# A change to a kernel

A Trainium2 kernel in Tile. Each change is traced through the code before it is run; then its result is given, and at the end why.

## The inputs

From the reference program:

~~~python
D_MODEL = 1024
BATCH = 1
SEQ = 512
DEPTH = 1
DEC_BATCH = 1
DEC_SEQ = 64
PAST_LEN = 512
CHUNK = 64
N_META = 16
RMS_EPS = 1e-6
SSD_HEADS = 16
SSD_HEAD_DIM = 64
SSD_GROUPS = 2
SSD_HPG = SSD_HEADS // SSD_GROUPS
SSD_STATE = 64
SSD_WIDTH = SSD_HEADS * SSD_HEAD_DIM
CONV_W = 4
CONV_DIM = SSD_WIDTH + 2 * SSD_GROUPS * SSD_STATE
S5_WIDTH = D_MODEL // 2
S5_GROUP_CH = 16
S5_GROUPS = S5_WIDTH // S5_GROUP_CH
S5_STATE = 64
SB_HEADS = 8
SB_HEAD_DIM = 64
SB_WIDTH = SB_HEADS * SB_HEAD_DIM
SB_BLOCK = 128
SB_SCALE = 1.0 / math.sqrt(SB_HEAD_DIM)
N_BRANCH = 3
D_FF = 4 * D_MODEL
OFF_Z = 0
OFF_XBC = OFF_Z + SSD_WIDTH
OFF_DT = OFF_XBC + CONV_DIM
OFF_U = OFF_DT + SSD_HEADS
OFF_Q = OFF_U + S5_WIDTH
OFF_K = OFF_Q + SB_WIDTH
OFF_V = OFF_K + SB_WIDTH
OFF_GATE = OFF_V + SB_WIDTH
IN_COLS = OFF_GATE + N_BRANCH * D_MODEL
kernel_name = 'hybrid_ssd_s5_stickbreak_stream_step'
~~~

The reference program's inputs, by name, type and shape:

~~~text
x_prompt: float32 [1, 512, 1024]
x_sample: float32 [1, 64, 1024]
cache_k: float32 [1, 1, 512, 8, 64]
cache_v: float32 [1, 1, 512, 8, 64]
state_conv: float32 [1, 1, 3, 1280]
state_ssd: float32 [1, 1, 2, 8, 64, 64]
state_s5_re: float32 [1, 1, 32, 64]
state_s5_im: float32 [1, 1, 32, 64]
meta_tokens: float32 [16, 1024]
norm_mix: float32 [1, 1024]
w_in: float32 [1, 1024, 7440]
conv_w: float32 [1, 4, 1280]
conv_b: float32 [1, 1280]
dt_bias: float32 [1, 16]
a_log: float32 [1, 16]
d_ssd: float32 [1, 16]
norm_ssd: float32 [1, 1024]
lam_re: float32 [1, 32, 64]
lam_im: float32 [1, 32, 64]
log_step: float32 [1, 32]
b_re: float32 [1, 32, 64, 16]
b_im: float32 [1, 32, 64, 16]
c_re: float32 [1, 32, 16, 64]
c_im: float32 [1, 32, 16, 64]
d_s5: float32 [1, 32, 16]
w_glu: float32 [1, 512, 2048]
q_norm: float32 [1, 64]
k_norm: float32 [1, 64]
w_lift_a: float32 [1, 1024, 1024]
w_lift_c: float32 [1, 512, 1024]
w_out: float32 [1, 1024, 1024]
norm_ffn: float32 [1, 1024]
w_up: float32 [1, 1024, 4096]
w_down: float32 [1, 4096, 1024]
~~~

## The kernel

This version passes the check below. Parts that the changes do not touch are left out, as marked.

~~~python
import math
from contextlib import ExitStack, nullcontext
import concourse.bass as bass
import concourse.tile as tile
from concourse import mybir
F32 = mybir.dt.float32
F32R = mybir.dt.float32r
BF16 = mybir.dt.bfloat16
I32 = mybir.dt.int32
AF = mybir.ActivationFunctionType
OP = mybir.AluOpType
PSUM = bass.MemoryType.PSUM
DRAM = bass.MemoryType.DRAM
TP, TS = 528, 64
T = TP + TS
NM = 16
TA = T - NM
H = T // 2
NB, NBS = TP // 8, TS // 8
NX = NB + 1 + NBS + 1
MB = NM // 8
NY = NX - 1 - MB
XW = 3 + TP + 3 + TS
CW = XW - 3
EPS = 1e-6
PI_A, PI_B, PI_C = 3.140625, 9.67502593994140625e-4, 1.5099579909783765e-7
LN2_A, LN2_B = 0.693359375, -2.12194440e-4
MAGIC = 12582912.0
# ... lines 29 to 34 stand in the diff
def _fields(d, spec):
    o = 0
    for n, w in spec:
        d[n] = (o, w)
        o += w
    return o
NA = _fields(PA, [("norm_mix", 8), ("norm_ffn", 8), ("norm_ssd", 8), ("conv_w", 40), ("conv_b", 10),
                  ("d_ssd", 8), ("q_norm", 1), ("k_norm", 1), ("dt_bias", 16), ("a_log", 16),
# ... lines 43 to 45 left out
CST = {}
NC_ = _fields(CST, [("ident", 128), ("tri", 128), ("blk", 128), ("msk", 128), ("msk_s", 64), ("eye2", 16)])
# ... lines 48 to 59 left out
OUTS = {"y_out": (8, 128, TA), "k_out": (4, 128, T), "v_out": (4, 128, T), "conv_out": (128, 10, 6),
        "ssd_out": (2, 128, 512), "s5_out": (128, 4, 16)}
def pack(x):
    import numpy as np
    f = np.ascontiguousarray
    xc = np.concatenate([x["meta_tokens"], x["x_prompt"][0], x["x_sample"][0]], axis=0)
    out = {"xT": f(xc.T).reshape(8, 128, T)}
# ... lines 67 to 97 left out
    st = lambda v: v.reshape(16, 128).T
    gc = lambda v: v.reshape(16, 128, 16).transpose(1, 0, 2).reshape(128, 256)
    dp = np.zeros((8, 16, 32, 16), w_in.dtype)
# ... lines 101 to 124 left out
def unpack(r):
# ... lines 126 to 132 left out
    s5 = r["s5_out"].transpose(1, 2, 0).reshape(4, 1, 1, 32, 64)
# ... lines 134 to 137 left out
def body(tc, io):
    nc = tc.nc
    V, S, G, PE, SP = nc.vector, nc.scalar, nc.gpsimd, nc.tensor, nc.sync
    def pool(name, bufs, **kw):
        return tc.tile_pool(name=name, bufs=bufs, **kw)
    with ExitStack() as ctx:
        const = ctx.enter_context(pool("const", 1))
        keep = ctx.enter_context(pool("keep", 1))
        wraw = ctx.enter_context(pool("wraw", 3))
        wspl = ctx.enter_context(pool("wspl", SPLITS))
        ev = ctx.enter_context(pool("ev", 2))
        dram = ctx.enter_context(pool("dram", 1, space=DRAM))
        psd = ctx.enter_context(pool("psd", 3, space=PSUM))
        psz = ctx.enter_context(pool("psz", 1, space=PSUM))
        psg = ctx.enter_context(pool("psg", 3, space=PSUM))
        pa = const.tile([128, NA], F32, name="pa")
        SP.dma_start(pa, io["pa"])
        A = lambda n, i=0, w=1: pa[:, PA[n][0] + i:PA[n][0] + i + w]
# ... lines 156 to 158 left out
        C = lambda n: cst[:, CST[n][0]:CST[n][0] + CST[n][1]]
# ... lines 160 to 162 left out
        one, eps = col[:, 0:1], col[:, 1:2]
        ones = const.tile([128, 128], F32, name="ones")
# ... lines 165 to 168 left out
        def tt(e, o, a, b, op):
            e.tensor_tensor(o, a, b, op=op)
# ... lines 171 to 188 left out
        def rstd_of(p, ss, size, out, n, tag):
            l = p.tile([128, 296], F32, name=tag + "l", tag=tag + "l")[:, :n]
            S.activation(l, ss, AF.Ln, scale=1.0 / size, bias=eps)
            S.activation(out, l, AF.Exp, scale=-0.5)
            V.scalar_tensor_tensor(l, ss, size * EPS, out, op0=OP.add, op1=OP.mult)
            tt(V, l, l, out, OP.mult)
            V.scalar_tensor_tensor(out, l, -3.0 * size, out, op0=OP.add, op1=OP.mult)
        def sigmoid(a, out, scale=1.0):
# ... lines 197 to 219 left out
        def load(i):
            if i < len(UNITS) and i not in loaded:
                w = wraw.tile([128, 1024], F32, name="w_raw", tag="w_raw")
                with (urgent() if i > 2 else nullcontext()):
                    SP.dma_start(w, io["wts"][i])
# ... lines 225 to 245 left out
        def mm3(ps, wh, wl, kt, xh, xl, cols, base=0, start=True, stop=True):
            for k in range(kt):
                c = slice((base + k) * 128, (base + k + 1) * 128)
                PE.matmul(ps, wh[:, c], xh[:, k, cols], start=start and k == 0, stop=False)
                PE.matmul(ps, wh[:, c], xl[:, k, cols], start=False, stop=False)
                PE.matmul(ps, wl[:, c], xh[:, k, cols], start=False, stop=stop and k == kt - 1)
        halves = [slice(0, H), slice(H, T)]
# ... lines 253 to 265 stand in the diff
                ahead(i)
            if weave:
                pss = [psd.tile([128, 512], F32, name="ps_d", tag="d") for _ in parts]
                for k in range(kt):
                    for ps, cols in zip(pss, parts):
                        mm3(ps[:, :cols.stop - cols.start], w[0], w[1], 1, xh[:, k:k + 1], xl[:, k:k + 1], cols,
                            base=base + k, start=k == 0, stop=k == kt - 1)
                for ps, cols in zip(pss, parts):
                    evac(cols, ps[:, :cols.stop - cols.start])
                return w
            for cols in parts:
                n = cols.stop - cols.start
                ps = psd.tile([128, 512], F32, name="ps_d", tag="d")
# ... lines 279 to 294 stand in the diff
        n1 = tc.alloc_tile_pool(name="n1", bufs=1)
        hu = n1.tile([128, 8, T], F32R, name="hu")
        hv = n1.tile([128, 8, T], F32R, name="hv")
        xt = n1.tile([128, 8, T], F32, name="xt")
        pb = s5p.tile([128, NBP], F32, name="pb")
        load(0)
        for k in range(8):
            SP.dma_start(xt[:, k, :], io["xT"][k])
        load(1)
        SP.dma_start(pb, io["pb"])
        SP.dma_start(cst, io["cst"])
        prepare(0)
        ps = psz.tile([128, 1024], F32, name="ps_w", tag="z")
        for _ in range(WARM):
            PE.matmul(ps[:, 0:128], ones, ones, start=True, stop=True)
        sqs = []
        rstd = n1.tile([128, T], F32, name="rstd")
        for k in range(8):
            x, g = xt[:, k, :], gm[:, k:k + 1]
            V.tensor_scalar(hu[:, k, :], x, g, None, op0=OP.mult)
            V.scalar_tensor_tensor(hv[:, k, :], x, g, hu[:, k, :].bitcast(F32), op0=OP.mult, op1=OP.subtract)
            sq = rstd if k == 7 else n1.tile([128, T], F32, name="nsq", tag="nsq%d" % (0, 1, 2, 1, 2, 1, 2)[k])
            S.activation(sq, x, AF.Square)
            if 0 < k < 5:
                tt(G, sqs[0], sqs[0], sq, OP.add)
            else:
                sqs.append(sq)
        norm_end(ev, sqs, rstd, halves)
        ident = C("ident")
        identb = const.tile([128, 128], BF16, name="identb")
        V.tensor_copy(identb, ident)
# ... lines 326 to 328 left out
        V.tensor_copy(blkr, C("blk"))
# ... lines 330 to 333 left out
        sg = const.tile([128, 8], F32, name="sg")
# ... lines 335 to 345 left out
        z_scr = dram.tile([8, 128, T], F32, name="z_scr")
        kd_scr = dram.tile([512, 15 * 16], F32, name="kd_scr")
        yb_scr = dram.tile([512, 8 * NY], F32, name="yb_scr")
        ya_scr = dram.tile([8, 128, T], F32, name="ya_scr")
# ... lines 350 to 352 left out
        dtr = keep.tile([32, T], F32, name="dtr", tag="dtr")
        conv_o = keep.tile([128, 10, 6], F32, name="conv_o", tag="conv_o")
# ... lines 355 to 360 left out
        def etile(n, tag, w=T, dt=F32):
            return ev.tile([128, 608], dt, name=n, tag=tag, bufs=BUFS[tag])[:, :w]
# ... lines 363 to 379 left out
        def do_qk(name, m, g, dst, parts):
            qs = etile("qs", "ea")
            sq = etile("qsq", "eb")
            sh = etile("qsh", "eb", dt=F32R)
            sl = etile("qsl", "ec", dt=F32R)
            rq = etile("rq", "ec")
            def evac(cols, ps):
# ... lines 387 to 390 left out
                pn = psg.tile([128, 512], F32, name="ps_q", tag="g")
# ... lines 392 to 442 left out
        done = {}
        s5v = {}
        late = {}
        def s5_parts():
            sp = s5p
            B = lambda n: pb[:, PB[n][0]:PB[n][0] + PB[n][1]]
# ... lines 449 to 464 left out
            sn, cs = new("sn"), new("cs")
# ... lines 466 to 508 left out
            for n in (1, 2, 4):
                sh = [128, n, 16]
# ... lines 511 to 528 left out
            em_r = new("em_r", [128, 16, NX])
            em_i = new("em_i", [128, 16, NX])
# ... lines 531 to 535 left out
            while e < NB:
                n = min(e, NB - e, 8)
                sh = [128, 16, n]
# ... lines 539 to 550 left out
            for cd, cc in ((cd_r, v16("c_re")), (cd_i, cni)):
                G.memset(cd, 0.0)
                for gl in range(2):
                    pp = slice(64 * gl, 64 * gl + 64)
# ... lines 555 to 557 left out
        def s5():
            for _ in range(9):
                yield
            B, v16, r8, pr, pi, bb_r, bb_i, em_r, em_i, cni, cd_r, cd_i = (
                s5v[n] for n in "B v16 r8 pr pi bb_r bb_i em_r em_i cni cd_r cd_i".split())
            sp = tc.alloc_tile_pool(name="s5", bufs=1)
# ... lines 564 to 584 left out
            fs = lambda x: x.rearrange("p s c -> p (s c)")
            for q in range(8):
                ba_r = sp.tile([128, 2, 8, 16], F32, name="ba_r", tag="ba_r%d" % (q % 2))
                ba_i = sp.tile([128, 2, 8, 16], F32, name="ba_i", tag="ba_i%d" % (q % 2))
                for t in range(2):
                    sh = [128, 8, 16]
# ... lines 591 to 596 left out
                for t in range(2):
                    tq = 2 * q + t
                    for j, (ba, cd) in enumerate(((ba_r, cd_r), (ba_i, cd_i))):
                        PE.transpose(ps[:, 256 * j + 128 * t:256 * j + 128 * t + 128], fs(ba[:, t]), ident)
                        PE.matmul(psk[:, 32 * tq:32 * tq + 32], fs(ba[:, t]), fs(cd[:, tq]), start=j == 0, stop=j == 1,
                                  skip_group_check=True)
# ... lines 603 to 616 left out
                er, ei = em_r[:, ts, :], em_i[:, ts, :]
                m = [sp.tile([128, 2, NX], F32, name="mo%d" % j, tag="mo%d" % j) for j in range(4)]
# ... lines 619 to 623 left out
                tt(G, d_i[:, ts, :], m[2], m[3], OP.subtract)
                yield
            tt(V, kd, psk, B("d_pat"), OP.add)
            kds = kd_scr[:, :]
            SP.dma_start(kds[:, 0:112].rearrange("(p r) c -> p r c", r=4),
                         zero[:, 0:112].unsqueeze(1).to_broadcast([128, 4, 112]))
# ... lines 630 to 635 left out
            yy = new("yy", [128, 2, 16 * NX])
# ... lines 637 to 639 left out
            yield
            x_r = sp.tile([128, 16, NX], F32, name="x_r", tag="d_r")
            x_i = sp.tile([128, 16, NX], F32, name="x_i", tag="d_i")
            tt(V, fl(x_r), fl(em_r), yy[:, 0, :], OP.mult)
            tt(V, fl(x_i), fl(em_r), yy[:, 1, :], OP.mult)
            tt(V, yy[:, 1, :], fl(em_i), yy[:, 1, :], OP.mult)
            tt(V, yy[:, 0, :], fl(em_i), yy[:, 0, :], OP.mult)
            tt(G, fl(x_r), fl(x_r), yy[:, 1, :], OP.subtract)
            tt(G, fl(x_i), fl(x_i), yy[:, 0, :], OP.add)
            so = new("so", [128, 4, 16])
            for j, (xx, c) in enumerate(((x_r, NB), (x_i, NB), (x_r, NX - 1), (x_i, NX - 1))):
                G.tensor_copy(so[:, j, :], xx[:, :, c])
# ... lines 652 to 661 stand in the diff
                tz = sp.tile([128, 4, 128], F32, name="tz", tag="tz%d" % (it % 2))
                for s in range(8):
                    SP.dma_start(tz[16 * s:16 * s + 16, :, :], kv[:, gs, (7 - s) * 16:(7 - s) * 16 + 128])
                oc = sp.tile([128, 4, 8, 16], F32, name="oc", tag="oc%d" % (it % 2))
                od = sp.tile([128, 4, 8, 16], F32, name="od", tag="od")
                sh = [128, 4, 8, 16]
                for e, o, j in ((V, oc, 0), (G, od, 1)):
                    tt(e, o, p2[j][:, gl, :, t0:t0 + 4].rearrange("p s t -> p t s").unsqueeze(3).to_broadcast(sh),
                       cc[:, j].rearrange("p (h t c) -> p h t c", h=2, c=16)[:, gl, t0:t0 + 4].unsqueeze(2)
                       .to_broadcast(sh), OP.mult)
                tt(V, oc, oc, od, OP.add)
                yield
                ps = psg.tile([128, 512], F32, name="ps_y5", tag="g")
                for j in range(4):
# ... lines 676 to 682 stand in the diff
                c0 = 2.0 * math.sqrt(2.0 / math.pi)
                sq = sp.tile([128, 4 * NY], F32, name="gsq", tag="gsq")
                S.activation(sq, ps[:, :4 * NY], AF.Square)
                V.scalar_tensor_tensor(sq, sq, 1.0 / 0.044715, ps[:, :4 * NY], op0=OP.add, op1=OP.mult)
                sigmoid(sq, sq, 0.044715 * c0)
                tt(V, yv, pv, sq.rearrange("p (g b) -> p g b", b=NY), OP.mult)
                yield
            yo = yb_scr[:, :].rearrange("(g c) (s b) -> s c g b", c=16, b=NY)
            for s in range(8):
                SP.dma_start(yo[s], y_sb[16 * s:16 * s + 16, :, :])
            sp.release()
# ... lines 694 to 699 stand in the diff
                x = lp.tile([128, 608], F32, name="ybl", tag="gt%d" % (m % 3))[:, :8 * NY]
                SP.dma_start(x, yb_scr[128 * m:128 * m + 128, :])
                x = x.rearrange("p (s b) -> p b s", b=NY)
                n = NB - MB
                for b0, b1, t0, t1 in ((0, n, NM, TP), (n + 1, NY, TP, T)):
                    o = lambda i: ybx[:, i, t0:t1].rearrange("p (b s) -> p b s", s=8)
                    split(x[:, b0:b1, :], o(m), o(4 + m))
                yield
        def attention():
            ap = tc.alloc_tile_pool(name="attn", bufs=2)
            a1 = tc.alloc_tile_pool(name="attn1", bufs=1)
# ... lines 711 to 714 left out
            hs = [slice(0, 64), slice(64, 128)]
            keys = [NM + 128 * (b + 1) for b in range(4)]
            mm = lambda *a, **b: PE.matmul(*a, skip_group_check=True, **b)
            def weights(z, view, w1, w2, scans):
# ... lines 719 to 722 left out
                for c0, n in scans:
                    x = w1[:, c0:c0 + n][:, ::-1]
                    V.tensor_tensor_scan(x, one.to_broadcast([128, n]), x, 1.0, op0=OP.mult, op1=OP.mult)
# ... lines 726 to 743 left out
            def turn(w, wt, segs):
# ... lines 745 to 748 left out
                for j0 in range(0, len(full), 4):
# ... lines 750 to 754 left out
                    if j0:
                        S.activation(o, i, AF.Copy)
                    else:
                        V.tensor_copy(o, i)
                pt = psg.tile([128, 512], F32, name="ps_t", tag="g")
                for j, c in enumerate(small):
                    PE.transpose(pt[:NM, 128 * j:128 * j + 128], w[:, c:c + NM], ident)
                n = 128 * len(small)
                S.activation(wt[:NM, 896:896 + n], pt[:NM, :n], AF.Copy)
            for t in range(4):
                v = a1.tile([128, T], F32, name="av", tag="av")
                kc = a1.tile([128, 512], F32, name="akc", tag="akc")
                ks = a1.tile([128, TS], F32, name="aks", tag="aks")
                qs = a1.tile([128, TS], F32, name="aqs", tag="aqs")
                vc = ap.tile([128, 4, 128], F32, name="avc", tag="avc")
                q2, kh, kl = [], [], []
                for h in range(2):
                    kd = a1.tile([128, TP], F32, name="akd", tag="akd")
                    qd = a1.tile([128, 512], F32, name="aqd", tag="aqd")
                    for j in range(2):
                        SP.dma_start(kd[hs[j], :], io["k_out"][t, hs[h], 0:TP])
                        SP.dma_start(qd[hs[j], :], q_scr[t, hs[h], NM:TP])
                    a = ap.tile([128, TP], F32R, name="akh", tag="akh")
                    b = ap.tile([128, TP], F32R, name="akl", tag="akl")
                    c = ap.tile([128, 512], F32R, name="aq2", tag="aq2")
                    split(kd, a, b)
                    S.activation(c, qd, AF.Copy)
                    tt(V, c[64:128], qd[64:128], c[64:128].bitcast(F32), OP.subtract)
                    kh.append(a)
                    kl.append(b)
                    q2.append(c)
                SP.dma_start(v, io["v_out"][t])
                SP.dma_start(ks, io["k_out"][t, :, TP:T])
                SP.dma_start(qs, q_scr[t, :, TP:T])
# ... lines 789 to 794 stand in the diff
                    PE.transpose(ps[:, 128 * j:128 * j + 128], v[:, NM + 128 * j:NM + 128 * j + 128], ident)
                S.activation(vt[:, 0:4, :], ps.rearrange("p (j c) -> p j c", c=128), AF.Copy)
                ps = psg.tile([128, 512], F32, name="ps_v", tag="g")
                PE.transpose(ps[:NM, 0:128], v[:, 0:NM], ident)
                PE.transpose(ps[:TS, 128:256], v[:, TP:T], ident)
                S.activation(vt[:NM, 4, :], ps[:NM, 0:128], AF.Copy)
                S.activation(vt[:TS, 5, :], ps[:TS, 128:256], AF.Copy)
                oc = ap.tile([128, T], F32, name="aoc", tag="aoc")
                yield
# ... lines 804 to 807 left out
                for h in range(2):
                    z = psz.tile([128, 1024], F32, name="ps_z", tag="z")
# ... lines 810 to 813 left out
                    ws.append(w2)
                    yield
                    if h == 1:
                        wt = ap.tile([128, 1152], F32, name="awt", tag="awt")
                        turn(ws[0], wt, big)
                        wts.append(wt)
                        yield
                z = psz.tile([128, 1024], F32, name="ps_z", tag="z")
# ... lines 822 to 827 left out
                yield
# ... lines 829 to 876 left out
                ws_ = ap.tile([NM, 512], F32, name="awt2", tag="awt2")
                S.activation(ws_, pt[:NM, :], AF.Copy)
                yield
                po = psg.tile([128, 512], F32, name="ps_o", tag="g")
                for kt in range(2):
                    for h in range(2):
                        mm(po[hs[h], 128:256], vt[:, kt, hs[h]], wt[:, 384 * h + 128 * kt:384 * h + 128 * kt + 128],
                           start=kt == 0, stop=False)
                for h in range(2):
                    mm(po[hs[h], 128:256], vt[:NM, 4, hs[h]], ws_[:, 256 * h + 128:256 * h + 256], start=False, stop=True)
                for h in range(2):
                    mm(po[hs[h], 0:128], vt[:, 0, hs[h]], wt[:, 384 * h + 256:384 * h + 384], start=True, stop=False)
                for h in range(2):
                    mm(po[hs[h], 0:128], vt[:NM, 4, hs[h]], ws_[:, 256 * h:256 * h + 128], start=False, stop=True)
                V.tensor_copy(oc[:, NM:NM + 256], po[:, 0:256])
                wt = ap.tile([128, 1152], F32, name="awt", tag="awt")
                pt = psg.tile([128, 512], F32, name="ps_t", tag="g")
                for j in range(4):
                    PE.transpose(pt[:, 128 * j:128 * j + 128], w4[:, 128 * j:128 * j + 128], ident)
                V.tensor_copy(wt[:, 0:512], pt)
                pt = psg.tile([128, 512], F32, name="ps_t", tag="g")
                PE.transpose(pt[:TS, 0:128], w4[:, 512:576], ident)
                S.activation(wt[:TS, 512:640], pt[:TS, 0:128], AF.Copy)
                yield
                po = psg.tile([128, 512], F32, name="ps_o", tag="g")
                for kt in range(4):
                    for h in range(2):
                        mm(po[hs[h], 0:TS], vc[:, kt, hs[h]], wt[:, 128 * kt + 64 * h:128 * kt + 64 * h + 64],
                           start=kt == 0, stop=False)
                for h in range(2):
                    mm(po[hs[h], 0:TS], vt[:TS, 5, hs[h]], wt[:TS, 512 + 64 * h:512 + 64 * h + 64],
                       start=False, stop=True)
                V.tensor_copy(oc[:, TP:T], po[:, 0:TS])
                SP.dma_start(oc_scr[t, :, on], oc[:, on])
                yield
# ... lines 912 to 923 stand in the diff
            ps = psg.tile([128, 512], F32, name="ps_dt2", tag="g")
            for c, (t0, n) in enumerate(chunks):
                PE.matmul(ps[:n, 16 * c:16 * c + 16], dtr[:, t0:t0 + n], C("eye2")[:32, :], start=True, stop=True,
                          skip_group_check=True)
            p3 = ps[:, 0:96].rearrange("p (c h) -> p c h", h=16)
            bias = A("dt_bias", 0, 16)
            tt(V, xdt[:, 1:5, :], p3[:, 1:5, :], bias.unsqueeze(1).to_broadcast([128, 4, 16]), OP.add)
            tt(V, xdt[:NM, 0, :], p3[:NM, 0, :], bias[:NM], OP.add)
            tt(V, xdt[:TS, 5, :], p3[:TS, 5, :], bias[:TS], OP.add)
            f2 = lambda x: x.rearrange("p c h -> p (c h)")
            na = dp.tile([128, 16], F32, name="na")
            expd(dp, A("a_log", 0, 16), na, [128, 16], "ea_")
# ... lines 936 to 944 stand in the diff
            tt(V, s2, s1, s1, OP.mult)
            V.tensor_scalar(sp_, s2, 1.0 / 17, None, op0=OP.mult)
            for c in (15, 13, 11, 9, 7, 5, 3):
                V.scalar_tensor_tensor(sp_, sp_, 1.0 / c, s2, op0=OP.add, op1=OP.mult)
# ... lines 949 to 955 stand in the diff
            V.tensor_copy(dt[:NM, 0, :], s3[:NM, 0, :])
            V.tensor_copy(dt[:TS, 5, :], s3[:TS, 5, :])
            dta = dp.tile(sh, F32, name="dta", tag="s1")
            tt(V, dta, dt, na.unsqueeze(1).to_broadcast(sh), OP.mult)
            ps = psg.tile([128, 512], F32, name="ps_ac", tag="g")
# ... lines 961 to 1027 stand in the diff
                        PE.transpose(px[:n, 128 * j:128 * j + 128], xc[:, 4 * q + j, :n], ident)
# ... lines 1029 to 1042 stand in the diff
                pst = psg.tile([128, 512], F32, name="ps_st", tag="g")
                for g in range(2):
                    PE.matmul(pst[64 * g:64 * g + 64, :], e["bt"][:n, 64 * g:64 * g + 64],
                              e["xe"][:n, 8 * g:8 * g + 8, :].rearrange("p h d -> p (h d)"), start=True, stop=True,
                              skip_group_check=True)
                sn = d2.tile([128, 512], F32, name="st", tag="st")
                if st is None:
                    V.tensor_copy(sn, pst)
                else:
                    tt(V, sn.rearrange("p (h d) -> p h d", d=64), st.rearrange("p (h d) -> p h d", d=64),
                       bd[:, c, :].unsqueeze(2).to_broadcast([128, 8, 64]), OP.mult)
                    tt(V, sn, sn, pst, OP.add)
                return sn
# ... lines 1056 to 1064 stand in the diff
                            oo = slice(64 * (h % 2), 64 * (h % 2) + 64)
                            gg = slice(64 * (h // 8), 64 * (h // 8) + 64)
                            a, b = ((xd[:kk, h, :], ar[:kk, h, :n]),
# ... lines 1068 to 1120 stand in the diff
                with urgent():
                    for _ in range(4):
                        pull()
            if m < 2:
                for k in range(4):
# ... lines 1126 to 1142 stand in the diff
        def until(n):
            while n not in done:
                pull()
        until("s5")
        lp, ybx = late["p"], late["ybx"]
        mix = keep.tile([128, 8, T], F32, name="mix", tag="hl")
        def gate_tile(j, m):
            g = lp.tile([128, 608], F32, name="gt", tag="gt%d" % (m % 3))
            SP.dma_start(g[:, on], g_scr[j][m, :, on])
            return g
        until("attn")
        ocx = keep.tile([128, 8, T], F32R, name="ocx", tag="hh")
        for m in range(8):
            g = gate_tile(1, m)
            s = etile("gls", "ec")
# ... lines 1158 to 1162 left out
            w = dense(("glu", m), ybx[:, 0:4], ybx[:, 4:8], ev_b, kt=4, base=4)
            dense(None, ybx[:, 0:4], ybx[:, 4:8], ev_a, kt=4, base=0, w=w)
            if m >= 4:
                x = etile("ocl", "eb")
                SP.dma_start(x[:, on], oc_scr[m - 4, :, on])
                split(x[:, on], ocx[:, m - 4, on], ocx[:, m, on])
        for m2 in range(4):
            w = None
            for j in range(2):
                m = 2 * m2 + j
                g = gate_tile(2, m)
                def ev_c(cols, ps):
# ... lines 1175 to 1181 stand in the diff
        def scaled_split(x, g, hi, lo):
# ... lines 1183 to 1191 stand in the diff
            g = gate_tile(0, m)
            def ev_l(cols, ps):
                tt(V, g[:, cols], ps, g[:, cols], OP.mult)
# ... lines 1195 to 1201 stand in the diff
        rstd2 = lp.tile([128, 608], F32, name="rstd2", tag="gt2")[:, :T]
        for m in range(8):
            x = etile("xr", "eb")
            SP.dma_start(x[:, on], io["xT"][m, :, on])
            def ev_o(cols, ps):
                tt(V, x2[:, m, cols], ps, x[:, cols], OP.add)
            dense(("out", m), mxh, mxl, ev_o)
            scaled_split(x2[:, m, on], A("norm_ffn", m), x2h[:, m, on], x2l[:, m, on])
            if m == 0:
                S.activation(sa2[:, on], x2[:, m, on], AF.Square)
            else:
                sq = etile("sq2", "ec")
                S.activation(sq[:, on], x2[:, m, on], AF.Square)
                tt(G, sa2[:, on], sa2[:, on], sq[:, on], OP.add)
        for f in range(2):
            fh = [keep.tile([128, 8, T], F32R, name="fh%d" % j, tag=("hh", "hl")[j]) for j in range(2)]
            fl = [lp.tile([128, 8, T], F32R, name="fl0", tag="ybx"),
                  l2.tile([128, 8, T], F32R, name="fl1", tag="fl1")]
            for m in range(16):
                r = etile("fr", "eb")
                def ev_u(cols, ps):
                    S.activation(r[:, cols], ps, AF.Relu)
                dense(("up", 16 * f + m), x2h, x2l, ev_u)
                sq = etile("fs", "ec")
                tt(V, sq[:, on], r[:, on], r[:, on], OP.mult)
                split(sq[:, on], fh[m // 8][:, m % 8, on], fl[m // 8][:, m % 8, on])
                if f == 0 and m == 0:
                    norm_end(ev, [sa2], rstd2, live)
                    V.scalar_tensor_tensor(rstd2[:, on], rstd2[:, on], 0.25 / 1024 ** 2, rstd2[:, on], op0=OP.mult, op1=OP.mult)
            for m in range(8):
                ws = []
                for c in range(2):
                    w, i = fetch(("dn", (f, m, c)))
                    ahead(i)
                    ws.append(w)
                for cols in live:
                    n = cols.stop - cols.start
                    ps = psd.tile([128, 512], F32, name="ps_d", tag="d")
                    for c in range(2):
                        mm3(ps[:, :n], ws[c][0], ws[c][1], 8, fh[c], fl[c], cols, start=c == 0, stop=c == 1)
                    t = etile("ft", "ea")
                    tt(V, t[:, cols], ps[:, :n], rstd2[:, cols], OP.mult)
                    tt(V, x2[:, m, cols], x2[:, m, cols], t[:, cols], OP.add)
# ... lines 1245 to 1250 stand in the diff
    import concourse.bacc as bacc
    from concourse.bass_utils import run_bass_kernel_spmd
    arrays = pack({k: np.asarray(v) for k, v in inputs.items()})
    nc = bacc.Bacc("TRN2", target_bir_lowering=False, num_devices=1)
    io = {k: nc.dram_tensor(k, a.shape, mybir.dt.from_np(a.dtype), kind="ExternalInput").ap()
          for k, a in arrays.items()}
    for k, s in OUTS.items():
        io[k] = nc.dram_tensor(k, s, F32, kind="ExternalOutput").ap()
    with tile.TileContext(nc, schedule_with_timeline_sim=True) as tc:
        body(tc, io)
    r = run_bass_kernel_spmd(nc, [arrays], core_ids=[0]).results[0]
    return unpack(r)
~~~

## The check

Each version is built for the chip and then run in the instruction-level simulator with its race detector on. The run must end, and the outputs must be finite and agree with the reference within bounds. A version can fail by a data race, a semaphore race, a deadlock, NaN or inf, wrong values, a read of memory that it has not written, or a refusal by the build. The simulator fills memory that was never written with NaN and refuses most reads of bytes that still belong to an earlier tile. Tile gives a tile its slot at its first write; tiles of one tag take their slots in the order in which the code first writes them, while other ready work may be reordered; a deadlock over slots is found when the kernel is built. The race detector takes semaphore waits and drains, with what follows from them, as order. Queue order serves between TensorE's matmuls and transposes, except in the row-tile case below; on another engine it does not order a compute instruction's write after an earlier compute instruction's read, whatever the distance. It also counts as data races, when nothing orders them, two engines on one PSUM bank and 32-partition quadrant, reads included; two matmuls from different row tiles of one tiling mode into one bank and quadrant; and two Pool instructions in which different Q7 cores both read or both write the same 16 partitions, the cores being counted from each operand's start partition. A wait on an engine's compute instruction covers its earlier compute instructions. Most reads of SBUF or PSUM bytes last written under another tensor's name are refused, padding included.

## Change 1, to the kernel above

~~~diff
--- before.py
+++ after.py
@@ -29,6 +29,7 @@
 LEAD = 120
 WARM = 14
 SPLITS = 3
+PACE = {"s5_parts": 2.0, "s5": 1.25, "attention": 1.25, "ssd": 1.0}
 BUFS = {"ea": 3, "eb": 4, "ec": 3}
 PA = {}
 PB = {}
@@ -253,13 +254,19 @@
         live = [slice(NM, NM + TA // 2), slice(NM + TA // 2, T)]
         on = slice(NM, T)
         pulls = []
+        credit = [0.0]
         def pull():
             while pulls:
                 try:
-                    next(pulls[0])
+                    next(pulls[0][0])
                     return
                 except StopIteration:
                     pulls.pop(0)
+        def side(kt):
+            credit[0] += pulls[0][1] * kt / 8 if pulls else 0.0
+            while credit[0] >= 1.0:
+                credit[0] -= 1.0
+                pull()
         def dense(u, xh, xl, evac, kt=8, base=0, w=None, parts=live, weave=False):
             if w is None:
                 w, i = fetch(u)
@@ -279,16 +286,15 @@
                 mm3(ps[:, :n], w[0], w[1], kt, xh, xl, cols, base=base)
                 with urgent():
                     evac(cols, ps[:, :n])
-                for _ in range(2):
-                    pull()
+                side(kt)
             return w
-        def norm_end(p, parts_of, out, parts):
+        def norm_end(p, parts_of, out, parts, size=1024):
             for cols in parts:
                 n = cols.stop - cols.start
                 ps = psg.tile([128, 512], F32, name="ps_n", tag="g")
                 for j, x in enumerate(parts_of):
                     PE.matmul(ps[:, :n], ones, x[:, cols], start=j == 0, stop=j == len(parts_of) - 1)
-                rstd_of(p, ps[:, :n], 1024, out[:, cols], n, "rs")
+                rstd_of(p, ps[:, :n], size, out[:, cols], n, "rs")
         gm = const.tile([128, 8], F32, name="gm")
         V.tensor_scalar(gm, A("norm_mix", 0, 8), -0.5 / 1024, None, op0=OP.mult)
         s5p = tc.alloc_tile_pool(name="s5p", bufs=1)
@@ -652,10 +658,10 @@
             SP.dma_start(io["s5_out"], so)
             yield
             y_sb = sp.tile([128, 32, NY], F32, name="y_sb", tag="yy")
-            xs = [s5p.tile([128, 16, NX], F32, name="xs%d" % gl, tag=("em_r", "em_i")[gl])[:, :, :NY] for gl in range(2)]
+            xs = [s5p.tile([128, 16, NX], F32, name="xs%d" % gl, tag=("em_r", "em_i")[gl]) for gl in range(2)]
             for gl in range(2):
                 for ri, x in enumerate((x_r, x_i)):
-                    SP.dma_start(xs[gl][64 * ri:64 * ri + 64], x[64 * gl:64 * gl + 64, :, MB:NX - 1])
+                    SP.dma_start(xs[gl][64 * ri:64 * ri + 64], x[64 * gl:64 * gl + 64])
             for it in range(8):
                 t0, gl = 4 * (it // 2), it % 2
                 gs = slice(2 * t0 + gl, 2 * t0 + 8, 2)
@@ -676,7 +682,7 @@
                     o = ps[:, j * NY:(j + 1) * NY]
                     PE.matmul(o, tz[:, j, :], ub[:, 2 * (t0 + j) + gl, MB + 1:NX], start=True, stop=False,
                               skip_group_check=True)
-                    PE.matmul(o, fs(oc[:, j]), xs[gl][:, t0 + j, :], start=False, stop=True, skip_group_check=True)
+                    PE.matmul(o, fs(oc[:, j]), xs[gl][:, t0 + j, MB:NX - 1], start=False, stop=True, skip_group_check=True)
                 yield
                 pv = ps[:, :4 * NY].rearrange("p (g b) -> p g b", b=NY)
                 yv = y_sb[:, gs, :]
@@ -694,6 +700,7 @@
             s5p.release()
             late["p"] = lp = tc.alloc_tile_pool(name="late", bufs=1)
             late["ybx"] = ybx = lp.tile([128, 8, T], F32R, name="ybx", tag="ybx")
+            late["dt"] = tc.alloc_tile_pool(name="dtp", bufs=1)
             done["s5"] = True
             yield
             for m in range(4):
@@ -789,6 +796,8 @@
                 SP.dma_start(kc, io["kc"][t])
                 SP.dma_start(vc, io["vc"][:, :, 128 * t:128 * t + 128])
                 yield
+                if t == 0:
+                    yield from steps()
                 vt = ap.tile([128, 6, 128], F32, name="avt", tag="avt")
                 ps = psg.tile([128, 512], F32, name="ps_v", tag="g")
                 for j in range(4):
@@ -912,12 +921,12 @@
             a1.release()
             ap.release()
             done["attn"] = True
-        def ssd():
-            dp = tc.alloc_tile_pool(name="ssd", bufs=1)
-            d2 = tc.alloc_tile_pool(name="ssd2", bufs=2)
-            tri = C("tri")
-            SP.dma_start(io["conv_out"], conv_o)
-            chunks = [(0, NM)] + [(NM + 128 * c, 128) for c in range(4)] + [(TP, TS)]
+        tri = C("tri")
+        chunks = [(0, NM)] + [(NM + 128 * c, 128) for c in range(4)] + [(TP, TS)]
+        sv = {}
+        def steps():
+            kp = late["dt"]
+            dp = tc.alloc_tile_pool(name="dtt", bufs=1)
             sh = [128, 6, 16]
             xdt = dp.tile(sh, F32, name="xdt")
             G.memset(xdt, 0.0)
@@ -936,9 +945,10 @@
             V.tensor_scalar(na, na, -1.0, None, op0=OP.mult)
             yield
             w96 = [128, 96]
-            e1, s1, s2, sp_ = (dp.tile(w96, F32, name=n, tag=n) for n in ("e1", "s1", "s2", "sp_"))
+            e1, s1, s2 = (dp.tile(w96, F32, name=n, tag=n) for n in ("e1", "s1", "s2"))
             V.scalar_tensor_tensor(s1, f2(xdt), -1.0, f2(xdt), op0=OP.mult, op1=OP.min)
             expd(dp, s1, e1, w96, "ed_")
+            sp_ = dp.tile(w96, F32, name="sp_", tag="ed_q")
             V.tensor_scalar(s1, e1, 2.0, None, op0=OP.add)
             V.reciprocal(s1, s1)
             tt(V, s1, s1, e1, OP.mult)
@@ -949,7 +959,7 @@
             V.scalar_tensor_tensor(sp_, sp_, 1.0, s1, op0=OP.add, op1=OP.mult)
             V.tensor_scalar(sp_, sp_, 2.0, None, op0=OP.mult)
             V.scalar_tensor_tensor(sp_, f2(xdt), 0.0, sp_, op0=OP.max, op1=OP.add)
-            dt = dp.tile(sh, F32, name="dt", tag="e1")
+            dt = kp.tile(sh, F32, name="dt")
             G.memset(dt, 0.0)
             s3 = sp_.rearrange("p (c h) -> p c h", h=16)
             V.tensor_copy(dt[:, 1:5, :], s3[:, 1:5, :])
@@ -961,67 +971,63 @@
             PE.matmul(ps[:, 0:96], tri, f2(dta), start=True, stop=True, skip_group_check=True)
             PE.matmul(ps[:, 96:192], ones, f2(dta), start=True, stop=True, skip_group_check=True)
             PE.matmul(ps[:96, 256:384], f2(dta), tri, start=True, stop=True, skip_group_check=True)
-            acm = dp.tile(sh, F32, name="acm", tag="s2")
+            acm = kp.tile(sh, F32, name="acm")
             V.tensor_copy(f2(acm), ps[:, 0:96])
             tot = dp.tile(sh, F32, name="tot", tag="ed_r")
             V.tensor_copy(f2(tot), ps[:, 96:192])
             acr = dp.tile([96, 128], F32, name="acr")
             V.tensor_copy(acr, ps[:96, 256:384])
             SP.dma_start(ac_scr[:, :], acr)
-            tend = dp.tile(sh, F32, name="tend")
+            tend = kp.tile(sh, F32, name="tend")
             tt(V, tend, tot, acm, OP.subtract)
             S.activation(tend, tend, AF.Exp)
-            bd = dp.tile([128, 6, 8], F32, name="bd")
+            bd = kp.tile([128, 6, 8], F32, name="bd")
             S.activation(bd[0:64], tot[0:64, :, 0:8], AF.Exp)
             S.activation(bd[64:128], tot[64:128, :, 8:16], AF.Exp)
             yield
+            sv.update(dt=dt, acm=acm, tend=tend, bd=bd)
+            dp.release()
+        def ssd():
+            yp = late["y"] = tc.alloc_tile_pool(name="late_y", bufs=1)
+            ya = late["ya"] = yp.tile([128, 8, T], F32, name="ya", tag="x2")
+            dp = tc.alloc_tile_pool(name="ssd", bufs=1)
+            d2 = tc.alloc_tile_pool(name="ssd2", bufs=2)
+            dt, acm, tend, bd = (sv[n] for n in ("dt", "acm", "tend", "bd"))
+            SP.dma_start(io["conv_out"], conv_o)
             acd = ac_scr[:, :].rearrange("(c h) i -> c h i", h=16)
             env = {}
             def fetch_chunk(c):
+                if c > 5:
+                    return
                 t0, n = chunks[c]
                 xo = t0 if c < 5 else t0 + 3
                 e = env[c] = {}
                 e["xc"] = xc = d2.tile([128, 10, 128], F32, name="xc", tag="xc")
                 SP.dma_start(xc[:, :, :n], x_scr[:, :, xo:xo + n].rearrange("m p t -> p m t"))
-                if c == 0:
-                    return
-                e["zc"] = zc = dp.tile([128, 8, 128], F32, name="zc", tag="zc")
-                e["ar"] = ar = d2.tile([128, 16, 128], F32, name="ar", tag="ar")
-                e["a2"] = a2 = dp.tile([128, 8, 128], F32, name="a2", tag="a2")
-                SP.dma_start(ar[:n, :, :n], acd[c, :, :n].unsqueeze(0).to_broadcast([n, 16, n]))
-                for g in range(2):
-                    SP.dma_start(a2[64 * g:64 * g + 64, :, :n],
-                                 acd[c, 8 * g:8 * g + 8, :n].unsqueeze(0).to_broadcast([64, 8, n]))
-                SP.dma_start(zc[:, :, :n], z_scr[:, :, t0:t0 + n].rearrange("m p t -> p m t"))
-            def prep(c):
+                if c > 0:
+                    e["ar"] = ar = d2.tile([128, 16, 128], F32, name="ar", tag="ar")
+                    SP.dma_start(ar[:, :, :n], acd[c, :, :n].unsqueeze(0).to_broadcast([128, 16, n]))
+            def turned(c):
                 t0, n = chunks[c]
                 e = env[c]
                 xc = e["xc"]
                 e["bt"] = bt = d2.tile([128, 128], F32, name="bt", tag="bt")
+                pb_ = [psg.tile([128, 512], F32, name="ps_bt", tag="g") for _ in range(1 + (c > 0))]
+                PE.transpose(pb_[0][:n, 0:128], xc[:, 8, :n], ident)
                 if c > 0:
-                    ar, a2 = e["ar"], e["a2"]
-                    pc = [psg.tile([128, 512], F32, name="ps_cb%d" % g, tag="g") for g in range(2)]
                     for g in range(2):
                         pp = slice(64 * g, 64 * g + 64)
-                        PE.matmul(pc[g][:n, 0:n], xc[pp, 8, :n], xc[pp, 9, :n], start=True, stop=True,
+                        PE.matmul(pb_[g][:n, 128:128 + n], xc[pp, 8, :n], xc[pp, 9, :n], start=True, stop=True,
                                   skip_group_check=True)
-                    cb = dp.tile([128, 2, 128], F32, name="cb")
+                S.activation(bt[:n], pb_[0][:n, 0:128], AF.Copy)
+                if c > 0:
+                    e["cb"] = cb = dp.tile([128, 2, 128], F32, name="cb")
                     for g in range(2):
-                        tt(V, cb[:n, g, :n], pc[g][:n, 0:n], tri[:n, :n], OP.mult)
-                    tt(V, ar[:n, :, :n], acm[:n, c, :].unsqueeze(2).to_broadcast([n, 16, n]), ar[:n, :, :n], OP.subtract)
-                    S.activation(ar[:n, :, :n], ar[:n, :, :n], AF.Relu)
-                    S.activation(ar[:n, :, :n], ar[:n, :, :n], AF.Exp, scale=-1.0)
-                    S.activation(a2[:, :, :n], a2[:, :, :n], AF.Exp)
-                    tt(G, a2[:, :, :n], a2[:, :, :n], xc[:, 9, :n].unsqueeze(1).to_broadcast([128, 8, n]), OP.mult)
-                    yield
-                pb_ = psg.tile([128, 512], F32, name="ps_bt", tag="g")
-                PE.transpose(pb_[:n, 0:128], xc[:, 8, :n], ident)
-                S.activation(bt[:n], pb_[:n, 0:128], AF.Copy)
+                        tt(V, cb[:n, g, :n], pb_[g][:n, 128:128 + n], tri[:n, :n], OP.mult)
                 e["xd"] = xd = d2.tile([128, 16, 64], F32, name="xd", tag="xd")
                 e["xe"] = xe = dp.tile([128, 16, 64], F32, name="xe", tag="xe")
                 if n == 64:
                     G.memset(xd[64:128], 0.0)
-                    G.memset(ar[64:128, :, :n], 0.0)
                 for q in range(2):
                     px = psg.tile([128, 512], F32, name="ps_x", tag="g")
                     for j in range(4):
@@ -1029,14 +1035,29 @@
                     tt(V, xd[:n, 8 * q:8 * q + 8, :], px[:n].rearrange("p (h d) -> p h d", d=64),
                        dt[:n, c, 8 * q:8 * q + 8].unsqueeze(2).to_broadcast([n, 8, 64]), OP.mult)
                 tt(G, xe[:n], xd[:n], tend[:n, c, :].unsqueeze(2).to_broadcast([n, 16, 64]), OP.mult)
-                if c > 0:
-                    for g in range(2):
-                        tt(V, ar[:n, 8 * g:8 * g + 8, :n], ar[:n, 8 * g:8 * g + 8, :n],
-                           cb[:n, g, :n].unsqueeze(1).to_broadcast([n, 8, n]), OP.mult)
-                    e["yw"] = yw = d2.tile([128, 8, 128], F32, name="yw", tag="yw")
-                    tt(G, yw[:, :, :n], xc[:, 0:8, :n], A("d_ssd", 0, 8).unsqueeze(2).to_broadcast([128, 8, n]),
-                       OP.mult)
-                yield
+            def decay(c):
+                t0, n = chunks[c]
+                e = env[c]
+                xc, ar = e["xc"], e["ar"]
+                e["a2"] = a2 = d2.tile([128, 8, 128], F32, name="a2", tag="a2")
+                for g in range(2):
+                    pp = slice(64 * g, 64 * g + 64)
+                    S.activation(a2[pp, :, :n], ar[pp, 8 * g:8 * g + 8, :n], AF.Exp)
+                tt(G, a2[:, :, :n], a2[:, :, :n], xc[:, 9, :n].unsqueeze(1).to_broadcast([128, 8, n]), OP.mult)
+                tt(V, ar[:n, :, :n], acm[:n, c, :].unsqueeze(2).to_broadcast([n, 16, n]), ar[:n, :, :n], OP.subtract)
+                if n == 64:
+                    G.memset(ar[64:128, :, :n], 0.0)
+                S.activation(ar[:n, :, :n], ar[:n, :, :n], AF.Relu)
+                S.activation(ar[:n, :, :n], ar[:n, :, :n], AF.Exp, scale=-1.0)
+            def weigh(c):
+                t0, n = chunks[c]
+                e = env[c]
+                ar, cb = e["ar"], e["cb"]
+                for g in range(2):
+                    tt(V, ar[:n, 8 * g:8 * g + 8, :n], ar[:n, 8 * g:8 * g + 8, :n],
+                       cb[:n, g, :n].unsqueeze(1).to_broadcast([n, 8, n]), OP.mult)
+                tt(G, ya[:, :, t0:t0 + n], e["xc"][:, 0:8, :n], A("d_ssd", 0, 8).unsqueeze(2).to_broadcast([128, 8, n]),
+                   OP.mult)
             def state(c, st):
                 t0, n = chunks[c]
                 e = env[c]
@@ -1056,9 +1077,9 @@
             def outputs(c, st):
                 t0, n = chunks[c]
                 e = env[c]
-                xd, ar, a2, yw = e["xd"], e["ar"], e["a2"], e["yw"]
+                xd, ar, a2 = e["xd"], e["ar"], e["a2"]
                 kk = 128 if n == 64 else n
-                py = psz.tile([128, 1024], F32, name="ps_y", tag="z")
+                e["py"] = py = psz.tile([128, 1024], F32, name="ps_y", tag="z")
                 for h0 in range(0, 8, 2):
                     for step in range(2):
                         for h in (h0, h0 + 1, h0 + 8, h0 + 9):
@@ -1068,53 +1089,67 @@
                                     (st[gg, 64 * (h % 8):64 * (h % 8) + 64], a2[gg, h % 8, :n]))[step]
                             PE.matmul(py[oo, 128 * (h // 2):128 * (h // 2) + n], a, b, start=step == 0, stop=step == 1,
                                       skip_group_check=True)
-                yn = yw[:, :, :n]
-                tt(V, yn, py.rearrange("p (m i) -> p m i", i=128)[:, :, :n], yn, OP.add)
-                tt(V, yn, yn, e["zc"][:, :, :n], OP.mult)
-                e["sq"] = sq = dp.tile([128, 8, 128], F32, name="sq", tag="sq")
-                S.activation(sq[:, :, :n], yn, AF.Square)
-                tt(G, sq[:, 0:7:2, :n], sq[:, 0:7:2, :n], sq[:, 1:8:2, :n], OP.add)
-                tt(G, sq[:, 0:5:4, :n], sq[:, 0:5:4, :n], sq[:, 2:7:4, :n], OP.add)
-            def finish(c):
+            def gather(c):
                 t0, n = chunks[c]
                 e = env.pop(c)
-                yw, sq = e["yw"], e["sq"]
-                pn = psg.tile([128, 512], F32, name="ps_sn", tag="g")
-                for g in range(2):
-                    PE.matmul(pn[:, g * n:g * n + n], ones, sq[:, 4 * g, :n], start=True, stop=True,
-                              skip_group_check=True)
-                rs = dp.tile([128, 256], F32, name="rsd")
-                rstd_of(dp, pn[:, :2 * n], 512, rs[:, :2 * n], 2 * n, "rd")
-                for g in range(2):
-                    tt(V, yw[:, 4 * g:4 * g + 4, :n], yw[:, 4 * g:4 * g + 4, :n],
-                       rs[:, g * n:g * n + n].unsqueeze(1).to_broadcast([128, 4, n]), OP.mult)
-                SP.dma_start(ya_scr[:, :, t0:t0 + n].rearrange("m p t -> p m t"), yw[:, :, :n])
+                o = ya[:, :, t0:t0 + n]
+                tt(V, o, e["py"].rearrange("p (m i) -> p m i", i=128)[:, :, :n], o, OP.add)
             fetch_chunk(0)
             fetch_chunk(1)
-            yield from prep(0)
+            for _ in range(3):
+                yield
+            turned(0)
+            yield
             st = state(0, None)
-            yield from prep(1)
+            yield
+            turned(1)
+            fetch_chunk(2)
+            yield
+            decay(1)
+            yield
+            weigh(1)
+            yield
             for c in range(1, 6):
                 if c < 5:
-                    fetch_chunk(c + 1)
+                    turned(c + 1)
+                    yield
+                    decay(c + 1)
+                    yield
                 outputs(c, st)
+                sn = state(c, st)
                 if c == 4:
-                    sp4 = state(c, st)
-                    SP.dma_start(io["ssd_out"][0], sp4)
+                    SP.dma_start(io["ssd_out"][0], sn)
                     st = dp.tile([128, 512], F32, name="st0")
                     SP.dma_start(st, io["ssd0"])
                 else:
-                    st = state(c, st)
+                    st = sn
+                fetch_chunk(c + 2)
                 yield
                 if c < 5:
-                    yield from prep(c + 1)
-                finish(c)
+                    weigh(c + 1)
+                gather(c)
                 yield
             SP.dma_start(io["ssd_out"][1], st)
             d2.release()
             dp.release()
             done["ssd"] = True
-        pulls.append(s5_parts())
+            late["n"] = tc.alloc_tile_pool(name="late_n", bufs=1)
+            sas = late["sa"] = [keep.tile([128, T], F32, name="sa0", tag="dtr"), late["n"].tile([128, T], F32, name="sa1")]
+            yield
+            for g in range(2):
+                sa = sas[g]
+                for m in range(4 * g, 4 * g + 4):
+                    z = etile("zl", "eb")
+                    SP.dma_start(z[:, on], z_scr[m, :, on])
+                    tt(V, ya[:, m, on], ya[:, m, on], z[:, on], OP.mult)
+                    if m % 4 == 0:
+                        S.activation(sa[:, on], ya[:, m, on], AF.Square)
+                    else:
+                        S.activation(z[:, on], ya[:, m, on], AF.Square)
+                        tt(V, sa[:, on], sa[:, on], z[:, on], OP.add)
+                    yield
+            done["gated"] = True
+        pulls.append((s5_parts(), PACE["s5_parts"]))
         for m in range(4):
             do_u(m)
             if m == 0:
@@ -1126,17 +1161,17 @@
                     normalise(4 * m + k)
         n1.release()
         do_dt()
-        pulls.append(s5())
+        pulls.append((s5(), PACE["s5"]))
         for m in range(4):
             do_qk("q", m, qg, q_scr, live)
             do_v(m)
             do_qk("k", m, kg, io["k_out"], halves)
-        pulls.append(attention())
+        pulls.append((attention(), PACE["attention"]))
         for m in range(10):
             do_xbc(m)
         for m in range(8):
             do_z(m)
-        pulls.append(ssd())
+        pulls.append((ssd(), PACE["ssd"]))
         for j in (1, 2, 0):
             for m in range(8):
                 do_gate(j, m)
@@ -1175,7 +1210,14 @@
                     tt(V, g[:, cols], ps, g[:, cols], OP.mult)
                 w = dense(("lc", m2), ocx[:, 0:4], ocx[:, 4:8], ev_c, kt=4, base=4 * j, w=w)
                 tt(G, mix[:, m, on], mix[:, m, on], g[:, on], OP.add)
-        until("ssd")
+        until("gated")
+        yp, ya = late["y"], late["ya"]
+        for g in range(2):
+            sa = late["sa"][g]
+            norm_end(ev, [sa], sa, live, 512)
+            for m in range(4 * g, 4 * g + 4):
+                tt(V, ya[:, m, on], ya[:, m, on], sa[:, on], OP.mult)
+        late["n"].release()
         l2 = tc.alloc_tile_pool(name="late2", bufs=1)
         yah = l2.tile([128, 8, T], F32R, name="yah", tag="yah")
         yal = l2.tile([128, 8, T], F32R, name="yal", tag="yal")
@@ -1183,9 +1225,7 @@
             S.activation(hi, x, AF.Copy, scale=g)
             V.scalar_tensor_tensor(lo, x, g, hi.bitcast(F32), op0=OP.mult, op1=OP.subtract)
         for m in range(8):
-            x = etile("yal_", "eb")
-            SP.dma_start(x[:, on], ya_scr[m, :, on])
-            scaled_split(x[:, on], sg[:, m:m + 1], yah[:, m, on], yal[:, m, on])
+            scaled_split(ya[:, m, on], sg[:, m:m + 1], yah[:, m, on], yal[:, m, on])
         mxh = keep.tile([128, 8, T], F32R, name="mxh", tag="hh")
         mxl = lp.tile([128, 8, T], F32R, name="mxl", tag="ybx")
         for m in range(8):
@@ -1195,7 +1235,7 @@
             dense(("la", m), yah, yal, ev_l)
             tt(V, mix[:, m, on], mix[:, m, on], g[:, on], OP.add)
             split(mix[:, m, on], mxh[:, m, on], mxl[:, m, on])
-        x2 = l2.tile([128, 8, T], F32, name="x2", tag="x2")
+        x2 = yp.tile([128, 8, T], F32, name="x2", tag="x2")
         x2h = l2.tile([128, 8, T], F32R, name="x2h", tag="yah")
         x2l = l2.tile([128, 8, T], F32R, name="x2l", tag="yal")
         sa2 = keep.tile([128, T], F32, name="sa2", tag="dtr")
@@ -1245,6 +1285,8 @@
                 if f == 1:
                     SP.dma_start(io["y_out"][m], x2[:, m, on])
         l2.release()
+        yp.release()
+        late["dt"].release()
         lp.release()
 def kernel(**inputs):
     import numpy as np
~~~

### Trace

1. Hunks in order.
- `PACE`, `credit`, `side(kt)`: side generators advance by credit, not two pulls per part; `pulls` holds pairs.
- `norm_end` gains `size`.
- s5: `xs` keeps all NX=76 columns; the matmul slices `MB:NX - 1`; pool `dtp` opens after `late`.
- attention: `yield from steps()` at t=0.
- `steps`: pool `dtt`; `sp_` takes tag `ed_q`; `dt, acm, tend, bd` go to `dtp`.
- `ssd`: pool `late_y` with `ya` (tag `x2`); `ar` loaded on 128 partitions; new `turned`, `decay`, `weigh`, `gather`; `pb_` on psg; `a2` moves to d2; `zc, yw, sq` go; gating uses `sa0` (tag `dtr`) and `sa1` (pool `late_n`).
- Tail: grouped norm in place; `x2` in `late_y`; releases.

2. `xs`. NY = 76−1−2 = 73, and columns 2:75 are 73 wide, as before. The full `x_r`, `x_i` are written by `tt(V, fl(x_r), ...)`. Same values.

3. Is `late["dt"]` set before `steps` reads it? `pull` drains `pulls[0]` before the next entry, so s5 ends before attention begins. `sv.update` likewise precedes `ssd`. No missing key. Slower pacing only moves side work later in trace order, so each side read still follows its producer. The `until` calls drain the rest.

4. Does `steps` read `dtr` after `do_dt`? `do_dt()` precedes `pulls.append((s5(), ...))`. `sa0` takes tag `dtr` only after the chunk loop, long after the `ps_dt2` matmuls. `sa2` follows the last read of `sa0`. The slot chain is in order.

5. Pool nesting. Open order: late, dtp, attn, attn1, dtt. `dtt` is released at the end of `steps`, then attn1 and attn. Next come late_y, ssd, ssd2; the last two are released; late_n opens and is released before late2. The end order l2, yp, dtp, lp is the exact reverse of opening. Consistent.

6. Tag `ed_q` for `sp_`. It is first written by `V.tensor_scalar(sp_, s2, 1.0 / 17, ...)`, after `expd` has produced `e1`. The body of `expd` is left out. A shared tag gives `sp_` the slot once the earlier tile's readers finish, and those all precede `e1`. No cycle appears in the printed lines.

7. PSUM slots across yields. psg has 3 slots. In `steps`, `ps_dt2` is fully read before the first yield, and `ps_ac` is copied out before the last. In `turned(c>0)`, `pb_[0]` and `pb_[1]` are read by the `bt` copy and the `cb` products; the two `px` tiles follow, and the second needs a slot whose readers wait on nothing later. `py` (psz, one slot) lives across one yield, and `gather(c)` precedes `outputs(c+1)`. Attention has finished by then.

8. `pb_[0]` bank contents. The fp32 transpose writes columns 0:128; the g=0 matmul with `start=True` writes 128:128+n. The Trainium skill, page "PSUM — Partial Sum Buffer", states that a first matmul clears bits over the bank and leaves the data. Columns 0:128 survive for the `bt` copy. The g=1 matmul (partitions 64:128) goes to its own tile `pb_[1]`, so the two K=64 row tiles do not share a bank.

9. Do the transpose and the g=0 matmul race in one bank? The transpose reads 128 partitions of `xc[:, 8, :n]`; the matmul reads partitions 0:64. These are different tiling modes, and both start at row 0. The detector's rule covers different row tiles of one mode, so queue order serves here. ScalarE and VectorE both read `pb_[0]`; Tile serialises two engines on one bank within a tile, which orders that pair.

10. d2 slots (two per tag), traced.
- `xc`: xc0, xc1 first. `fetch_chunk(2)` follows `turned(0)`, the only reader of xc0. At c=1 `fetch_chunk(3)` needs xc1's slot; its last reader `weigh(1)` is earlier. At c=3, xc5 replaces xc3, last read by `weigh(3)` at c=2.
- `ar`: ar1, ar2, then ar3 after `outputs(1)`; ar5 after `outputs(3)`.
- `a2`: `decay(2)` at c=1 takes the second slot; `decay(3)` at c=2 follows `outputs(1)`.
- `xd`, `bt`: `turned(2)` replaces chunk 0, read by `state(0)`. Same pattern onward.
- `st`: for c = 1 to 4 `state(c)` reads one slot and writes the other. At c=4, sn4 is stored; sn5 replaces sn3, read by `outputs(4)` and `state(4)`.

11. dp slots (one per tag). `cb`: `turned(c+1)` follows `weigh(c)`. Fine. `xe`: `state` reads `e["xe"][:n, ...]`. In trip c=1 the order is `turned(2)`, `decay(2)`, `outputs(1)`, `state(1)`. `turned(2)` writes xe2 with `tt(G, xe[:n], xd[:n], tend...)`, while xe1 is read only later by `state(1)`. `xe = dp.tile(..., tag="xe")` and `dp` has bufs=1. In the passing code `state(c)` came before `prep(c + 1)`. So xe2's write must wait for the `state(1)` matmuls.

12. Is that wait a cycle or only a reorder? `state(1)` matmuls need bt1, xe1 and a psg slot for `pst`. They do not need xe2. The tag `g` first-write order is: `pb_` pair and two `px` of `turned(2)`, any dense-side tiles, then `pst`. The `px` readers are `tt(V, xd...)`, which need xd2's slot, freed by `tt(G, xe0...)` long before. None of them needs xe2. So `pst` obtains a slot without the xe2 write. Other ready work may be reordered, so the matmuls can run first, free xe1, and the GpSimd write follows. Later GpSimd work in trace order, `tt(G, a2...)` of `decay(2)`, is not needed by `state(1)`. Between the yields, dense work uses psd and `ev` tiles; any psg tile there is released by ScalarE and VectorE readers independent of xe2. Trips 2 to 4 repeat this. No cycle is found; this is the nearest approach to deadlock.

13. `decay` values. `ar` now holds the raw row on all partitions, so `ar[pp, 8g:8g+8, :n]` equals the old `a2` load, read before the in-place subtract. Both operands start on the same partition. For c=5 `G.memset(ar[64:128, :, :n], 0.0)` follows that read, and `outputs` reads `ar[:128, h, :64]`, all written.

14. `ya` coverage. Chunks 1 to 5 cover 16:528 and 528:592, exactly `on`. `weigh` writes x·d, `gather` adds `py`, gating multiplies by z: the old order. `z` is overwritten by Square after its read.

15. Norm in place. `norm_end(ev, [sa], sa, live, 512)` reads `sa[:, cols]`, then writes the same columns; the second part is disjoint. n=288 fits the 296-wide scratch. Size 512 matches the old `rstd_of(..., 512, ...)`. `x2` takes `ya`'s slot after the `scaled_split` reads.

16. Space. During ssd, `ya` adds 18944 bytes and `a2` 4096, while `zc`, `sq` and `yw` free 16384 and `steps` temporaries leave. Attention gains `dtt` and `dtp`, a few KiB. The total cannot be formed.

17. Weighing. No certain fault follows. The riskiest access is the single-slot `xe` write traced before `state(c)`; it is closed because `state`'s matmuls depend on nothing that waits for it. Space during attention remains the other open risk. The forecast is a pass.

Verdict before the run: it passes the check (chance of passing: 62 in 100).

### Result

The version passed the check.

## Why change 1 passed

A near version failed with a data race:

~~~text
PsumBankConflict: PSUM bank conflict (core 0): PE WRITE(ps_bt_6008) and the earlier PE WRITE(ps_bt_6008) both use PSUM bank 6, partitions 0-31, and nothing orders them: the earlier instruction is PE instruction #3304 and engine PE is only synchronized with PE instructions through #3252. PSUM collision: two Tensor Engine matmuls from different row tiles (stationary operands at SBUF partitions 0 and 64, tiling mode 64x128) write the same PSUM bank quadrant (partitions 0-127 and 0-127) without ordering. The PE array runs different row tiles of one tiling mode concurrently; on trn2 this is NRT error 1004 (PSUM_COLLISION) at 4 or more fp32 columns per matmul and silently wrong sums at 1-2 columns [cut]
~~~

From that version to this one:

~~~diff
--- before.py
+++ after.py
@@ -1013,16 +1013,16 @@
                 xc = e["xc"]
                 e["bt"] = bt = d2.tile([128, 128], F32, name="bt", tag="bt")
-                pb_ = psg.tile([128, 512], F32, name="ps_bt", tag="g")
-                PE.transpose(pb_[:n, 0:128], xc[:, 8, :n], ident)
+                pb_ = [psg.tile([128, 512], F32, name="ps_bt", tag="g") for _ in range(1 + (c > 0))]
+                PE.transpose(pb_[0][:n, 0:128], xc[:, 8, :n], ident)
                 if c > 0:
                     for g in range(2):
                         pp = slice(64 * g, 64 * g + 64)
-                        PE.matmul(pb_[:n, 128 + 128 * g:128 + 128 * g + n], xc[pp, 8, :n], xc[pp, 9, :n], start=True,
-                                  stop=True, skip_group_check=True)
-                S.activation(bt[:n], pb_[:n, 0:128], AF.Copy)
+                        PE.matmul(pb_[g][:n, 128:128 + n], xc[pp, 8, :n], xc[pp, 9, :n], start=True, stop=True,
+                                  skip_group_check=True)
+                S.activation(bt[:n], pb_[0][:n, 0:128], AF.Copy)
                 if c > 0:
                     e["cb"] = cb = dp.tile([128, 2, 128], F32, name="cb")
-                    tt(V, cb[:n, :, :n], pb_[:n, 128:384].rearrange("p (g i) -> p g i", i=128)[:, :, :n],
-                       tri[:n, :n].unsqueeze(1).to_broadcast([n, 2, n]), OP.mult)
+                    for g in range(2):
+                        tt(V, cb[:n, g, :n], pb_[g][:n, 128:128 + n], tri[:n, :n], OP.mult)
                 e["xd"] = xd = d2.tile([128, 16, 64], F32, name="xd", tag="xd")
                 e["xe"] = xe = dp.tile([128, 16, 64], F32, name="xe", tag="xe")
~~~

The tightest place is `turned(c)` for c > 0. Its two matmuls read `xc[pp, 8, :n]` and `xc[pp, 9, :n]` from partitions 0:64 and 64:128, so they are two row tiles of one tiling mode, and both write output partitions `:n`.

The rule comes from the Trainium skill, page "PSUM — Partial Sum Buffer": TensorE writes from different row tiles of one tiling mode into one bank and quadrant collide when nothing orders them. The message states the same rule.

The line that keeps it right is `pb_ = [psg.tile(...) for _ in range(1 + (c > 0))]` with output `pb_[g][:n, 128:128 + n]`. Each group gets its own live tile, hence its own bank. The original kernel was protected the same way by `pc[g]`.

The near version wrote both into one tile, at `128 + 128 * g`: columns 128 and 256 onward of one 512-column bank. Its message names two PE writes to `ps_bt_6008`, bank 6, stationary operands at partitions 0 and 64, mode 64x128; these are the g=0 and g=1 matmuls, the only writers of a `ps_bt` tile in that mode. Disjoint columns did not help.

The 128-partition transpose still shares `pb_[0]` with the g=0 matmul. The detector counts only row tiles of one mode; that pairing on a chip is not run.

The trace in hindsight. Step 8 decided it: the g=1 matmul "goes to its own tile `pb_[1]`".

Step 9 holds as a statement of the detector's rule; it claims no chip guarantee. Step 10 is false for `xd` in saying that chunk 0 is "read by `state(0)`": `state` reads `e["bt"]` and `e["xe"]` only, and the reader of chunk 0's `xd` is `tt(G, xe[:n], xd[:n], ...)` in `turned(0)`, as step 12 has it. That reader is also earlier than `turned(2)`, so the slot order stands.

The pass settles, for the build and simulator, the single-slot `xe` wait of steps 11 and 12 and the space total of step 16. Step 17 ranked `xe` as riskiest, while the near failure lay at step 8's bank split. Step 6 rested on the left-out `expd`; steps 3, 4 and 12 rested partly on left-out dense-side code.

To carry over. When matmuls of one tiling mode whose operands start at partitions 0 and 64, with nothing to order them, are moved or packed into a PSUM tile, check that each row tile keeps its own bank; different columns of one bank on the same output partitions still collide.
